# A change to a kernel

A Trainium2 kernel in Tile. Each change is traced through the code before it is run; then its result is given, and at the end why.

## The inputs

From the reference program:

~~~python
D_MODEL = 1024
BATCH = 1
SEQ = 256
DEPTH = 2
N_MIXERS = 2
PLE_DIM = 256
FFN_HIDDEN = ((8 * D_MODEL // 3 + 255) // 256) * 256
DA_HEADS = 8
DA_HEAD_DIM = D_MODEL // (2 * DA_HEADS)
Q_BLOCK = 128
NA_HEADS = 16
NA_HEAD_DIM = D_MODEL // NA_HEADS
GRID_W = 64
NA_KR = 8
NA_KC = 16
NORM_EPS = 1e-6
SUBLN_EPS = 1e-5
DEPTH_2 = 1
N_META = 16
D_MIX = D_MODEL
HEAD_DIM = 64
D_ATTN = D_MIX // 2
N_ATTN_HEADS = D_ATTN // HEAD_DIM
D_CONV = D_MIX - D_ATTN
N_CONV_GROUPS = D_CONV // HEAD_DIM
CONV_WIDTH = 3
D_FF = 4 * D_MODEL
EPS = 1e-5
NEG_INF = -1e30
D_IN_PROJ = 3 * D_ATTN + N_ATTN_HEADS + 3 * D_CONV
_drawn_inputs = setup_inputs
def setup_inputs(seed=0):
    out = dict(first_inputs(seed))
    for name, value in second_inputs(seed + 1).items():
        if name != "x":
            out[name + "_2"] = value
    return out
def setup_inputs(seed=0):
    import zlib
    import numpy as np
    out = dict(_drawn_inputs(seed))
    spreads = {}
    factors = {'norm_ple': 4.416,
     'da_lambda_k1': 8.0,
     'da_lambda_q2': 8.0,
     'out_norm_g_2': 3.834,
     'norm_mlp_g_2': 3.586,
     'final_norm_g_2': 2.697}
    for name, (base, spread) in spreads.items():
        noise = np.random.default_rng([zlib.crc32(name.encode()), seed]).standard_normal(out[name].shape)
        drawn = base * np.exp(spread * noise) if base else spread * noise
        out[name] = __import__('jax').numpy.asarray(drawn.astype(out[name].dtype))
    for name, factor in factors.items():
        out[name] = (out[name] * factor).astype(out[name].dtype)
    return out
~~~

## The kernel

This version passes the check below. Parts that the changes do not touch are left out, as marked.

~~~python
from contextlib import ExitStack
import concourse.bass as bass
import concourse.tile as tile
from concourse import mybir
from concourse._compat import with_exitstack
F32 = mybir.dt.float32
F32R = mybir.dt.float32r
AF = mybir.ActivationFunctionType
ALU = mybir.AluOpType
AX = mybir.AxisListType
PSUM = bass.MemoryType.PSUM
D = 1024
T = 256
NK = 8
FH = 2816
NFB = FH // 128
NMETA = 16
L2 = T + NMETA
NHALF = 313
RAWB = 8
HB = 6
LA = HB - 2
VEC = {}
def _vec_layout():
    o = 0
    for name, n in (
        ("nmix0", 8), ("nmix1", 8), ("nffn0", 8), ("nffn1", 8), ("nple0", 8), ("nple1", 8),
        ("nfin", 8), ("nmix2", 8), ("nmlp2", 8), ("nfin2", 8), ("subln", 1), ("bq", 8), ("bk", 8),
        ("ong", 8), ("cw", 12), ("bf", 1), ("lam", 4),
    ):
        VEC[name] = (o, n)
        o += n
    return o
NVEC = _vec_layout()
C_ID, C_DIST, C_MASK, C_IND, NCST = 0, 128, 640, 1184, 1186
class WeightStream:
    def __init__(self, nc, W, rawp, hp):
        self.nc, self.W, self.rawp, self.hp = nc, W, rawp, hp
        self.plan = []
        self.raw, self.parts = {}, {}
        self.ndma = self.nconv = 0
    def load_to(self, n):
        while self.ndma < min(n, NHALF):
            j = self.ndma
            t = self.rawp.tile([128, 1024], F32, tag="raw", name=f"raw{j}")
            self.nc.sync.dma_start(out=t, in_=self.W[j])
            self.raw[j] = t
            self.ndma += 1
    def conv_to(self, n):
        nc = self.nc
        while self.nconv < min(n, NHALF):
            j = self.nconv
            self.load_to(j + 1)
            raw = self.raw.pop(j)
            hi = self.hp.tile([128, 1024], F32R, tag="whi", name=f"whi{j}")
            lo = self.hp.tile([128, 1024], F32R, tag="wlo", name=f"wlo{j}")
            nc.scalar.copy(out=hi, in_=raw)
            nc.vector.tensor_tensor(out=lo, in0=raw, in1=hi.bitcast(F32), op=ALU.subtract)
            self.parts[j] = (hi, lo)
            self.nconv += 1
            self.load_to(self.nconv + RAWB)
    def take(self, src, n=1):
        i = len(self.plan)
        j, s = divmod(i, 8)
        assert s + n <= 8
        for q in range(n):
            name, layer, r, c = src
            self.plan.append((name, layer, r, c + 128 * q))
        self.conv_to(j + 1 + LA)
        for old in [q for q in self.parts if q < j]:
            del self.parts[old]
        hi, lo = self.parts[j]
        return hi[:, 128 * s:128 * (s + n)], lo[:, 128 * s:128 * (s + n)]
@with_exitstack
def tile_two_block_transformer(
    ctx: ExitStack,
    tc: tile.TileContext,
    W: bass.AP,
# ... lines 79 to 86 left out
):
    nc = tc.nc
    pe, act, dve, pool = nc.tensor, nc.scalar, nc.vector, nc.gpsimd
    rawp = ctx.enter_context(tc.tile_pool(name="rawp", bufs=RAWB))
    hp = ctx.enter_context(tc.tile_pool(name="hp", bufs=HB))
    cp = ctx.enter_context(tc.tile_pool(name="cp", bufs=1))
    xp = ctx.enter_context(tc.tile_pool(name="xp", bufs=2))
    tp = ctx.enter_context(tc.tile_pool(name="tp", bufs=3))
    mmp = ctx.enter_context(tc.tile_pool(name="mmp", bufs=5, space=PSUM))
    axp = ctx.enter_context(tc.tile_pool(name="axp", bufs=3, space=PSUM))
    ws = WeightStream(nc, W, rawp, hp)
    def mm_bank(name="mm"):
        return mmp.tile([128, 512], F32, tag="mm", name=name)
    def aux_bank(name="aux"):
        return axp.tile([128, 512], F32, tag="aux", name=name)
    def tmp(tag, n=T, dt=F32, bufs=None):
        return tp.tile([128, n], dt, tag=tag, name=tag, **({"bufs": bufs} if bufs else {}))
    ctx.enter_context(tc.manual_schedule())
    pin = cp.tile([128, 2, 2, T], F32, name="pin")
    nc.sync.dma_start(out=pin[:, 0], in_=pT[0])
    ws.load_to(2)
    vec = cp.tile([128, NVEC], F32, name="vec")
    nc.sync.dma_start(out=vec, in_=vecs)
    h = [cp.tile([128, T], F32, name=f"h{k}") for k in range(NK)]
    for k in range(NK):
        nc.sync.dma_start(out=h[k], in_=xT[k])
    cs = cp.tile([128, C_DIST], F32, name="cs")
    nc.sync.dma_start(out=cs, in_=cst[:, :C_DIST])
    ws.load_to(5)
    ind = cp.tile([128, 2], F32, name="ind")
    nc.sync.dma_start(out=ind, in_=cst[:, C_IND:C_IND + 2])
    nc.sync.dma_start(out=pin[:, 1], in_=pT[1])
    meta = cp.tile([128, NK, NMETA], F32, name="meta")
    nc.sync.dma_start(out=meta, in_=metaT)
    ws.load_to(RAWB)
    ident = cs[:, C_ID:C_ID + 128]
    ones = cp.tile([128, 128], F32, name="ones")
    dve.memset(ones, 1.0)
    onesn = cp.tile([128, 2], F32, name="onesn")
    dve.memset(onesn, 1.0 / D)
    mhalf = cp.tile([128, 8], F32, name="mhalf")
    pool.memset(mhalf, -0.5)
    def V(name, k=0):
        o, n = VEC[name]
        return vec[:, o + k:o + k + 1]
    def mm3(ps, w, x, start, stop):
        wh, wl = w
        xh, xl = x
        pe.matmul(out=ps, lhsT=wh, rhs=xh, start=start, stop=False)
        pe.matmul(out=ps, lhsT=wl, rhs=xh, start=False, stop=False)
        pe.matmul(out=ps, lhsT=wh, rhs=xl, start=False, stop=stop)
    def gemm_steps(nk, cols, src, rhs, evict, first=4, n=T):
        nm = len(cols)
        groups = [list(range(min(first, nm)))] + [[m] for m in range(first, nm)]
        for g in groups:
            banks = {m: mm_bank(f"mm{m}") for m in g}
            for k in range(nk):
                for m in g:
                    def step(k=k, m=m, banks=banks):
                        name, layer, c = src(cols[m])
                        mm3(banks[m][:, :n], ws.take((name, layer, 128 * k, c)), rhs(k),
                            k == 0, k == nk - 1)
                        if k == nk - 1:
                            evict(m, banks[m])
                    yield step
    def run(steps, hooks=None):
        for i, s in enumerate(steps):
            s()
            if hooks and i in hooks:
                hooks[i]()
    class Norm:
        def __init__(self, g, eps, last=False):
            self.g, self.eps = g, eps
            self.acc = tmp("acc", bufs=2)
            self.x = {}
            self.last = last
        def block(self, k):
            if not self.last:
                self.x[k] = split_scaled(h[k], V(self.g, k), f"x{k}")
            self.sumsq(k)
        def sumsq(self, k):
            if k == 0:
                act.activation(out=self.acc, in_=h[k], func=AF.Square)
            else:
                sq = tmp("sq", bufs=2)
                act.activation(out=sq, in_=h[k], func=AF.Square)
                dve.tensor_tensor(out=self.acc, in0=self.acc, in1=sq, op=ALU.add)
        def col(self):
            self.r = col_rstd(self.acc, self.eps)
            self.dg = diag(self.r)
        def bcast(self):
            ps = bcast_mm(self.dg)
            self.rb = cp.tile([128, T], F32, tag="rb", name="rb", bufs=2)
            act.copy(out=self.rb, in_=ps[:, :T])
            return ps
        def rhs(self, k):
            return self.x[k]
    def split_scaled(src, gcol, tag, n=T):
        xh = xp.tile([128, L2], F32R, tag=f"h{tag}", name=f"h{tag}")
        xl = xp.tile([128, L2], F32R, tag=f"l{tag}", name=f"l{tag}")
        split_into(xh[:, :n], xl[:, :n], src, gcol)
        return xh[:, :n], xl[:, :n]
    def split_into(xh, xl, src, gcol):
        act.activation(out=xh, in_=src, func=AF.Copy, scale=gcol)
        dve.scalar_tensor_tensor(out=xl, in0=src, scalar=gcol, in1=xh.bitcast(F32),
                                 op0=ALU.mult, op1=ALU.subtract)
    def col_ms(acc):
        ps = aux_bank("colps")
        for tb in range(2):
            pe.matmul(out=ps[:, 2 * tb:2 * tb + 2], lhsT=acc[:, 128 * tb:128 * tb + 128],
                      rhs=onesn, start=True, stop=True)
        return ps[:, 0:4:2]
    def rpow(m, n=2, tag="rc"):
        r = cp.tile([128, 8], F32, tag=tag, name=tag, bufs=4)
        pool.tensor_tensor(out=r[:, :n], in0=m[:, :n], in1=mhalf[:, :n], op=ALU.pow)
        return r
    def col_rstd(acc, eps):
        ms = col_ms(acc)
        m = cp.tile([128, 8], F32, tag="mc", name="mc", bufs=4)
        dve.tensor_scalar(out=m[:, :2], in0=ms, scalar1=eps, scalar2=None, op0=ALU.add)
        return rpow(m)
    def diag(r):
        dg = tmp("dg", bufs=2)
        for tb in range(2):
            dve.tensor_scalar(out=dg[:, 128 * tb:128 * tb + 128], in0=ident,
                              scalar1=r[:, tb:tb + 1], scalar2=None, op0=ALU.mult)
        return dg
    def bcast_mm(dg):
        ps = aux_bank("bps")
        for tb in range(2):
            s = slice(128 * tb, 128 * tb + 128)
            pe.matmul(out=ps[:, s], lhsT=ones, rhs=dg[:, s], start=True, stop=True)
        return ps
    def transpose(out, in_):
        k = in_.shape[0]
        pe.transpose(out=out, in_=in_, identity=ident[:k, :k])
    proj = [cp.tile([128, T], F32, name=f"proj{k}") for k in range(NK)]
    def ple_proj(i):
        ph = tp.tile([128, 2, T], F32R, tag="ph", name="ph", bufs=1)
        pl = tp.tile([128, 2, T], F32R, tag="pl", name="pl", bufs=1)
        act.copy(out=ph, in_=pin[:, i])
        dve.tensor_tensor(out=pl, in0=pin[:, i], in1=ph.bitcast(F32), op=ALU.subtract)
        def evict(m, ps):
            act.copy(out=proj[m], in_=ps[:, :T])
        run(gemm_steps(2, range(8), lambda c: ("ple_w_proj", i, 128 * c),
                       lambda k: (ph[:, k], pl[:, k]), evict, first=1))
    def ffn(i, nm, nxt):
        with ExitStack() as es:
            fp = es.enter_context(tc.tile_pool(name=f"ffn{i}", bufs=1))
# ... lines 236 to 238 left out
            def evict(m, ps):
                w, b = order[m]
                if w == "ffn_w_gate":
                    g1 = tmp("t1")
                    dve.tensor_tensor(out=g1, in0=ps[:, :T], in1=nm.rb, op=ALU.mult)
                    s = tmp("t2")
                    act.activation(out=s, in_=g1, func=AF.Silu)
                    st[b] = s
                else:
                    hd = tmp("t3")
                    dve.tensor_tensor(out=hd, in0=ps[:, :T], in1=st.pop(b), op=ALU.mult)
                    hh = fp.tile([128, T], F32R, name=f"hh{b}")
                    hl = fp.tile([128, T], F32R, name=f"hl{b}")
                    act.copy(out=hh, in_=hd)
                    dve.tensor_tensor(out=hl, in0=hd, in1=hh.bitcast(F32), op=ALU.subtract)
                    hid[b] = (hh, hl)
            run(gemm_steps(NK, order, lambda c: (c[0], i, 128 * c[1]), nm.rhs, evict),
                {9: nm.col, 19: nm.bcast})
            def evict2(m, ps):
                t = tmp("t1")
                dve.tensor_tensor(out=t, in0=ps[:, :T], in1=nm.rb, op=ALU.mult)
                dve.tensor_tensor(out=h[m], in0=h[m], in1=t, op=ALU.add)
                nxt.block(m)
            run(gemm_steps(NFB, range(NK), lambda c: ("ffn_w_down", i, 128 * c),
                           lambda k: hid[k], evict2))
    def ple(i, nm, nxt):
        def evict(m, ps):
            g1 = tmp("t1")
            dve.tensor_tensor(out=g1, in0=ps[:, :T], in1=nm.rb, op=ALU.mult)
            s = tmp("t2")
            act.activation(out=s, in_=g1, func=AF.Sigmoid)
            t = tmp("t3")
            dve.tensor_tensor(out=t, in0=s, in1=proj[m], op=ALU.mult)
            dve.tensor_tensor(out=h[m], in0=h[m], in1=t, op=ALU.add)
            nxt.block(m)
        run(gemm_steps(NK, range(NK), lambda c: ("ple_w_gate", i, 128 * c), nm.rhs, evict),
            {9: nm.col, 19: nm.bcast})
    def out_proj(name, layer, parts, nxt):
        def evict(m, ps):
            dve.tensor_tensor(out=h[m], in0=ps[:, :T], in1=h[m], op=ALU.add)
            nxt.block(m)
        return gemm_steps(NK, range(NK), lambda c: (name, layer, 128 * c),
                          lambda k: parts[k], evict)
    def take_n(it, n):
        for _ in range(n):
            s = next(it, None)
            if s is None:
                return
            s()
    def v_natural(name, nm, evict):
        banks = [[mm_bank(f"v{tb}{n}") for n in range(2)] for tb in range(2)]
        for k in range(NK):
            xh, xl = nm.rhs(k)
            for n in range(2):
                wh, wl = ws.take((name, 0, 128 * k, 2 * D + 512 * n), 4)
                for tb in range(2):
                    s = slice(128 * tb, 128 * tb + 128)
                    ps = banks[tb][n]
                    pe.matmul(out=ps, lhsT=xh[:, s], rhs=wh, start=(k == 0), stop=False)
                    pe.matmul(out=ps, lhsT=xh[:, s], rhs=wl, start=False, stop=False)
                    pe.matmul(out=ps, lhsT=xl[:, s], rhs=wh, start=False, stop=(k == NK - 1))
            if k == 2:
                nm.col()
# ... lines 302 to 306 left out
    def diff_attention(nm, nxt):
        with ExitStack() as es:
            ap = es.enter_context(tc.tile_pool(name="da", bufs=3))
            dist = ap.tile([128, 2, T], F32, name="dist", bufs=1)
# ... lines 311 to 313 left out
            lp = ap.tile([128, 2], F32, name="lp", bufs=1)
            dve.tensor_tensor(out=lp, in0=vec[:, o0:o0 + 2], in1=vec[:, o0 + 2:o0 + 4], op=ALU.mult)
            lps = aux_bank("lps")
            pe.matmul(out=lps[:, :2], lhsT=ones, rhs=lp, start=True, stop=True)
            le = ap.tile([128, 2], F32, name="le", bufs=1)
            act.activation(out=le, in_=lps[:, :2], func=AF.Exp)
            lam = ap.tile([128, 1], F32, name="lam", bufs=1)
            lam_init = 0.8 - 0.6 * 1.0
            dve.tensor_scalar(out=lam, in0=le[:, 0:1], scalar1=le[:, 1:2], scalar2=lam_init,
                              op0=ALU.subtract, op1=ALU.add)
            sub8 = ap.tile([128, 1], F32, name="sub8", bufs=1)
            dve.tensor_scalar(out=sub8, in0=V("subln"), scalar1=1.0 - lam_init, scalar2=None,
                              op0=ALU.mult)
            vt = [ap.tile([128, D], F32, name=f"v{tb}", bufs=1) for tb in range(2)]
            def evict_v(tb, n, ps):
                act.activation(out=vt[tb][:, 512 * n:512 * n + 512], in_=ps, func=AF.Copy,
                               scale=nm.r[:, tb:tb + 1])
            v_natural("da_w_qkv", nm, evict_v)
            rb8 = ap.tile([128, T], F32, name="rb8", bufs=1)
            act.mul(out=rb8, in_=nm.rb, mul=-0.125)
            S = {}
            def project(i):
                qt = ap.tile([128, T], F32, tag="q", name="q")
                kt = ap.tile([128, T], F32, tag="k", name="k")
                def evict(m, ps):
                    dve.tensor_tensor(out=(qt, kt)[m], in0=ps[:, :T], in1=(rb8, nm.rb)[m],
                                      op=ALU.mult)
                run(gemm_steps(NK, range(2), lambda c: ("da_w_qkv", 0, D * c + 128 * i), nm.rhs,
                               evict, first=1))
                S[i] = dict(q=qt, k=kt)
            def scores(i):
                s = S[i]
                bt = ap.tile([128, 2, T], F32, tag="bt", name="bt", bufs=2)
                act.mul(out=bt, in_=dist, mul=2.0 ** -(i + 1))
                mn = ap.tile([128, 4], F32, tag="mn", name="mn")
                sm = ap.tile([128, 4], F32, tag="sm", name="sm")
# ... lines 350 to 356 left out
                for qb in range(2):
                    e = ap.tile([128, 2, T], F32, tag="e", name="e", bufs=4)
# ... lines 359 to 368 left out
            def combine(i):
                s = S[i]
                rc = ap.tile([128, 4], F32, tag="rcp", name="rcp")
                dve.reciprocal(out=rc, in_=s["sm"])
                c1 = ap.tile([128, 2], F32, tag="c1", name="c1")
                dve.tensor_scalar(out=c1, in0=rc[:, 1:4:2], scalar1=lam, scalar2=None, op0=ALU.mult)
                s["a"] = []
                for qb in range(2):
                    e = s["e"][qb]
                    act.activation(out=e[:, 1], in_=e[:, 1], func=AF.Copy, scale=c1[:, qb:qb + 1])
                    a = ap.tile([128, T], F32, tag="a", name="a", bufs=4)
# ... lines 380 to 382 left out
            def trans(i):
                s = S[i]
                ps = aux_bank("T")
                for qb in range(2):
                    for kb in range(2):
                        transpose(ps[:, kb * T + 128 * qb:kb * T + 128 * qb + 128],
                                  s["a"][qb][:, 128 * kb:128 * kb + 128])
                aT = ap.tile([128, 2, T], F32, tag="aT", name="aT", bufs=2)
                act.copy(out=aT, in_=ps.rearrange("p (a b) -> p a b", a=2))
                s["aT"] = aT
            def av(i):
# ... lines 394 to 401 left out
                ss = ap.tile([128, 2], F32, tag="ss", name="ss")
# ... lines 403 to 407 left out
                m = ap.tile([128, 2], F32, tag="ms", name="ms")
# ... lines 409 to 411 left out
                on = ap.tile([128, T], F32, tag="on", name="on", bufs=2)
# ... lines 413 to 418 left out
            def outT_(i):
                s = S.pop(i)
                ps = aux_bank("oT")
                for qb in range(2):
                    sl = slice(128 * qb, 128 * qb + 128)
                    transpose(ps[:, sl], s["on"][:, sl])
                o[i] = split_scaled(ps[:, :T], sub8, f"x{i}")
            wo = out_proj("da_w_o", 0, o, nxt)
            H = 8
# ... lines 428 to 443 left out
    def nbr_attention(nm, nxt):
        with ExitStack() as es:
            ap = es.enter_context(tc.tile_pool(name="na", bufs=3))
            vt = [ap.tile([128, D], F32, name=f"v{tb}", bufs=1) for tb in range(2)]
            bv = ap.tile([128, D], F32, name="bv", bufs=1)
            nc.sync.dma_start(out=bv, in_=bvb)
            bias = {}
            def load_bias(hd):
                b = ap.tile([128, 2, T], F32, tag="nb", name="nb", bufs=4)
                nc.sync.dma_start(out=b, in_=nab[hd])
                bias[hd] = b
            for hd in range(2):
                load_bias(hd)
            bq8 = ap.tile([128, NK], F32, name="bq8", bufs=1)
# ... lines 458 to 460 left out
            def evict_v(tb, n, ps):
                sl = slice(512 * n, 512 * n + 512)
                dve.scalar_tensor_tensor(out=vt[tb][:, sl], in0=ps, scalar=nm.r[:, tb:tb + 1],
                                         in1=bv[:, sl], op0=ALU.mult, op1=ALU.add)
            v_natural("na_w_qkv", nm, evict_v)
            S = {}
            def project(j):
                qt = ap.tile([128, T], F32, tag="q", name="q")
                kt = ap.tile([128, T], F32, tag="k", name="k")
                def evict(m, ps):
                    t = tmp("t1")
                    dve.tensor_tensor(out=t, in0=ps[:, :T], in1=nm.rb, op=ALU.mult)
                    if m == 0:
                        act.activation(out=qt, in_=t, func=AF.Identity, scale=0.125,
                                       bias=bq8[:, j:j + 1])
                    else:
                        act.activation(out=kt, in_=t, func=AF.Identity, bias=V("bk", j))
# ... lines 478 to 483 left out
            def scores(j):
                s = S[j]
                mx = ap.tile([128, 4], F32, tag="mn", name="mx")
                nx = ap.tile([128, 4], F32, tag="nx", name="nx")
                sm = ap.tile([128, 4], F32, tag="sm", name="sm")
                rc = ap.tile([128, 4], F32, tag="rcp", name="rcp")
                for hh in range(2):
                    b = bias.pop(2 * j + hh)
                    ps = aux_bank("sc")
                    e = ap.tile([128, 2, T], F32, tag="e", name="e", bufs=4)
# ... lines 494 to 512 left out
            def combine(j):
                s = S[j]
                dve.reciprocal(out=s["rc"], in_=s["sm"])
                for hh in range(2):
                    e = s["e"][hh]
                    for qb in range(2):
                        c = 2 * hh + qb
                        dve.tensor_scalar(out=e[:, qb], in0=e[:, qb], scalar1=s["rc"][:, c:c + 1],
                                          scalar2=None, op0=ALU.mult)
            def trans(j):
                s = S[j]
                s["aT"] = {}
                for hh in range(2):
                    ps = aux_bank("T")
                    for qb in range(2):
                        for kb in range(2):
                            transpose(ps[:, kb * T + 128 * qb:kb * T + 128 * qb + 128],
                                      s["e"][hh][:, qb, 128 * kb:128 * kb + 128])
                    aT = ap.tile([128, 2, T], F32, tag="aT", name="aT", bufs=4)
                    act.copy(out=aT, in_=ps.rearrange("p (a b) -> p a b", a=2))
                    s["aT"][hh] = aT
            o = {}
            def av(j):
                s = S.pop(j)
                ps = aux_bank("av")
                for hh in range(2):
# ... lines 539 to 542 left out
                xh = xp.tile([128, L2], F32R, tag=f"hx{j}", name=f"hx{j}")
                xl = xp.tile([128, L2], F32R, tag=f"lx{j}", name=f"lx{j}")
                act.copy(out=xh[:, :T], in_=ps[:, :T])
                dve.tensor_tensor(out=xl[:, :T], in0=ps[:, :T], in1=xh[:, :T].bitcast(F32),
                                  op=ALU.subtract)
                o[j] = (xh[:, :T], xl[:, :T])
            wo = out_proj("na_w_o", 0, o, nxt)
            H = 8
            for i in range(H + 2):
                if i < H:
                    project(i)
                else:
                    take_n(wo, (12, 12)[i - H])
                if 0 <= i - 2 < H:
# ... lines 557 to 564 left out
    class Norm2(Norm):
        def __init__(self):
            super().__init__("nfin", 1e-6)
            self.acc2 = tmp("acc2", bufs=1)
            self.gg = cp.tile([128, NK], F32, name="gg")
            o1, o2 = VEC["nfin"][0], VEC["nmix2"][0]
            dve.tensor_tensor(out=self.gg, in0=vec[:, o1:o1 + NK], in1=vec[:, o2:o2 + NK],
                              op=ALU.mult)
            for k in range(NK):
                xh = xp.tile([128, L2], F32R, tag=f"hx{k}", name=f"hx{k}")
                xl = xp.tile([128, L2], F32R, tag=f"lx{k}", name=f"lx{k}")
                split_into(xh[:, :NMETA], xl[:, :NMETA], meta[:, k], V("nmix2", k))
                self.x[k] = (xh, xl)
            accm = tmp("accm", 128, bufs=1)
            dve.memset(accm, 0.0)
            mq = tmp("mq", 128, bufs=1)
            act.activation(out=mq, in_=meta.rearrange("p k t -> p (k t)"), func=AF.Square)
            dve.tensor_reduce(out=accm[:, :NMETA], in_=mq.rearrange("p (k t) -> p t k", k=NK),
                              axis=AX.X, op=ALU.add)
            ps = aux_bank("colm")
            pe.matmul(out=ps[:, :2], lhsT=accm, rhs=onesn, start=True, stop=True)
            m = cp.tile([128, 8], F32, tag="mc", name="mcm", bufs=4)
            dve.tensor_scalar(out=m[:, :1], in0=ps[:, 0:1], scalar1=1e-5, scalar2=None, op0=ALU.add)
            r = rpow(m, 1)
            dg = tmp("dg", bufs=2)
            dve.tensor_scalar(out=dg[:, :128], in0=ident, scalar1=r[:, 0:1], scalar2=None,
                              op0=ALU.mult)
            ps = aux_bank("bm")
            pe.matmul(out=ps[:, :128], lhsT=ones, rhs=dg[:, :128], start=True, stop=True)
            self.R = cp.tile([128, L2], F32, name="R")
            act.copy(out=self.R[:, :NMETA], in_=ps[:, :NMETA])
        def block(self, k):
            xh, xl = self.x[k]
            split_into(xh[:, NMETA:], xl[:, NMETA:], h[k], self.gg[:, k:k + 1])
            self.sumsq(k)
            sq = self.acc2 if k == 0 else tmp("sq", bufs=2)
            act.activation(out=sq, in_=h[k], func=AF.Square, scale=V("nfin", k))
            if k:
                dve.tensor_tensor(out=self.acc2, in0=self.acc2, in1=sq, op=ALU.add)
        def col(self):
            self.r = col_rstd(self.acc, self.eps)
            ms2 = col_ms(self.acc2)
            m = cp.tile([128, 8], F32, tag="mc", name="mc2", bufs=4)
            dve.tensor_tensor(out=m[:, :2], in0=ms2, in1=self.r[:, :2], op=ALU.mult)
            dve.tensor_tensor(out=m[:, :2], in0=m[:, :2], in1=self.r[:, :2], op=ALU.mult)
            dve.tensor_scalar(out=m[:, :2], in0=m[:, :2], scalar1=1e-5, scalar2=None, op0=ALU.add)
            r2 = rpow(m)
            dve.tensor_tensor(out=r2[:, :2], in0=r2[:, :2], in1=self.r[:, :2], op=ALU.mult)
            self.dg = diag(r2)
            self.dg1 = diag(self.r)
        def bcast(self):
            ps = bcast_mm(self.dg)
            act.copy(out=self.R[:, NMETA:], in_=ps[:, :T])
            ps = bcast_mm(self.dg1)
            self.rb = cp.tile([128, T], F32, tag="rb", name="rb1", bufs=2)
            act.copy(out=self.rb, in_=ps[:, :T])
    def mixer2(nm, nxt):
        with ExitStack() as es:
            ap = es.enter_context(tc.tile_pool(name="fa", bufs=2))
            mask = ap.tile([128, 2, L2], F32, name="mask", bufs=1)
            nc.sync.dma_start(out=mask, in_=cst[:, C_MASK:C_MASK + 2 * L2].rearrange(
                "p (a b) -> p a b", a=2))
            R8 = ap.tile([128, T], F32, name="R8", bufs=1)
            R2 = ap.tile([128, L2], F32, name="R2", bufs=1)
            cum = ap.tile([32, L2], F32, name="cum", bufs=1)
            cumq = ap.tile([128, 2, 8], F32, name="cumq", bufs=1)
            S = {j: {} for j in range(4)}
            o = {}
            QK = {"k": 512, "q": 0, "v": 1024, "f": 1536, "b": 1544, "c": 2056, "u": 2568}
            def after_bcast():
                nm.bcast()
                act.mul(out=R8, in_=nm.R[:, NMETA:], mul=-0.125)
                act.activation(out=R2, in_=nm.R, func=AF.Square)
            def gate(ps):
                def t(nm_):
                    return ap.tile([32, L2], F32, tag=nm_, name=nm_, bufs=1)
                z, e, w, w2, acc = t("fz"), t("fe"), t("fw"), t("fw2"), t("facc")
                dve.tensor_tensor(out=z, in0=ps[:32, :L2], in1=nm.R[:32], op=ALU.mult)
                dve.tensor_scalar(out=z, in0=z, scalar1=V("bf")[:32], scalar2=None, op0=ALU.add)
                dve.tensor_scalar(out=e, in0=z, scalar1=-1.0, scalar2=None, op0=ALU.mult)
                dve.tensor_tensor(out=e, in0=e, in1=z, op=ALU.min)
                act.activation(out=e, in_=e, func=AF.Exp)
                dve.tensor_scalar(out=w, in0=e, scalar1=2.0, scalar2=None, op0=ALU.add)
                dve.reciprocal(out=w, in_=w)
                dve.tensor_tensor(out=w, in0=w, in1=e, op=ALU.mult)
                dve.tensor_tensor(out=w2, in0=w, in1=w, op=ALU.mult)
                dve.tensor_scalar(out=acc, in0=w2, scalar1=1.0 / 15, scalar2=1.0 / 13,
                                  op0=ALU.mult, op1=ALU.add)
                for c in (11, 9, 7, 5, 3, 1):
                    dve.tensor_tensor(out=acc, in0=acc, in1=w2, op=ALU.mult)
                    dve.tensor_scalar(out=acc, in0=acc, scalar1=1.0 / c, scalar2=None, op0=ALU.add)
                dve.scalar_tensor_tensor(out=acc, in0=acc, scalar=2.0, in1=w, op0=ALU.mult,
                                         op1=ALU.mult)
                dve.scalar_tensor_tensor(out=acc, in0=z, scalar=0.0, in1=acc, op0=ALU.min,
                                         op1=ALU.subtract)
                dve.memset(w, 1.0)
                dve.tensor_tensor_scan(out=cum, data0=w, data1=acc, initial=0.0, op0=ALU.mult,
                                       op1=ALU.add)
            def cum_cols():
                ps = aux_bank("cq")
                for qb in range(2):
                    c0 = NMETA + 128 * qb
                    pe.transpose(out=ps[:, 32 * qb:32 * qb + 32], in_=cum[:, c0:c0 + 128],
                                 identity=ident[:32, :32])
                dve.tensor_copy(out=cumq, in_=ps[:, :64].rearrange("p (a b) -> p a b", a=2)[:, :, :8])
            def evict_qkv(what, j, ps):
# ... lines 671 to 673 left out
                elif what == "k":
                    s["k"] = ap.tile([128, L2], F32, tag="k", name="k")
                    dve.tensor_tensor(out=s["k"], in0=ps[:, :L2], in1=nm.R, op=ALU.mult)
                elif what == "q":
                    s["q"] = ap.tile([128, T], F32, tag="q", name="q")
                    dve.tensor_tensor(out=s["q"], in0=ps[:, NMETA:L2], in1=R8, op=ALU.mult)
                else:
                    s["vT"] = ap.tile([128, L2], F32, tag="vT", name="vT")
                    dve.tensor_tensor(out=s["vT"], in0=ps[:, :L2], in1=nm.R, op=ALU.mult)
            def rhs_all(k):
                xh, xl = nm.x[k]
                return xh, xl
            def src(c):
                what, j = c
                return ("w_in_2", 0, (QK[what] + 128 * j) if what != "f" else -1)
            def project(items, first, hooks=None):
                run(gemm_steps(NK, items, src, rhs_all,
                               lambda m, ps: evict_qkv(items[m][0], items[m][1], ps),
                               first=first, n=L2), hooks)
            def v_trans(j):
                s = S[j]
                ps = aux_bank("vt")
                for i, (a, b) in enumerate(((16, 144), (144, 272), (0, 16))):
                    pe.transpose(out=ps[:b - a, 128 * i:128 * i + 128], in_=s["vT"][:, a:b],
                                 identity=ident)
                v = ap.tile([128, 3, 128], F32, tag="v", name="v")
                act.copy(out=v[:, :2], in_=ps[:, :256].rearrange("p (a b) -> p a b", a=2))
                act.copy(out=v[:16, 2], in_=ps[:16, 256:384])
                s["v"] = v
            def scores(j):
                s = S[j]
                mn = ap.tile([128, 4], F32, tag="mn", name="mn")
                s["sm"] = ap.tile([128, 4], F32, tag="sm", name="sm")
                s["e"] = {}
                for hh in range(2):
# ... lines 709 to 720 left out
                    for qb in range(2):
# ... lines 722 to 724 left out
                        dk = ap.tile([128, L2], F32, tag="dk", name="dk", bufs=3)
# ... lines 726 to 728 left out
                        e = ap.tile([128, L2], F32, tag="e", name="e", bufs=6)
# ... lines 730 to 735 left out
            def trans(j):
# ... lines 737 to 739 left out
                for hh in range(2):
# ... lines 741 to 747 left out
                    aT = ap.tile([128, 384], F32, tag="aT", name="aT", bufs=3)
                    act.copy(out=aT, in_=ps[:, :384])
                    s["aT"][hh] = aT
                am = ap.tile([16, 512], F32, tag="am", name="am", bufs=1)
                act.copy(out=am, in_=pm[:16])
                s["am"] = am
            def av(j):
# ... lines 755 to 770 left out
                rs = ap.tile([128, 4, 1], F32, tag="rs", name="rs")
                dve.reciprocal(out=rs[:, :, 0], in_=s["sm"])
                on = ap.tile([128, 4, 64], F32, tag="on", name="on")
# ... lines 774 to 777 left out
                ss = ap.tile([128, 4], F32, tag="ss", name="ss")
# ... lines 779 to 782 left out
                r = ap.tile([128, 4, 1], F32, tag="rr", name="rr")
# ... lines 784 to 786 left out
            def out_trans(j):
                on = S[j]["on"].rearrange("p a b -> p (a b)")
                ps = aux_bank("oT")
                for qb in range(2):
                    sl = slice(128 * qb, 128 * qb + 128)
                    transpose(ps[:, sl], on[:, sl])
                o[j] = split_scaled(ps[:, :T], V("ong", j), f"x{j}")
            C = {}
            def evict_conv(what, j, ps):
                if what == "c":
                    C["cu"] = ap.tile([128, L2], F32, tag="cu", name="cu")
                    dve.tensor_tensor(out=C["cu"], in0=ps[:, :L2], in1=R2, op=ALU.mult)
                elif what == "u":
                    cu = C["cu"]
                    dve.tensor_tensor(out=cu, in0=ps[:, :L2], in1=cu, op=ALU.mult)
                    y = ap.tile([128, T], F32, tag="y", name="y")
                    act.activation(out=y, in_=cu[:, 14:14 + T], func=AF.Copy, scale=V("cw", j))
                    for kk in (1, 2):
                        dve.scalar_tensor_tensor(out=y, in0=cu[:, 14 + kk:14 + kk + T],
                                                 scalar=V("cw", 4 * kk + j), in1=y, op0=ALU.mult,
                                                 op1=ALU.add)
                    C["y"] = y
                else:
                    y = C["y"]
                    bR = tmp("t1")
                    dve.tensor_tensor(out=bR, in0=ps[:, NMETA:L2], in1=nm.R[:, NMETA:], op=ALU.mult)
                    dve.tensor_tensor(out=y, in0=y, in1=bR, op=ALU.mult)
                    sq = tmp("sq", bufs=2)
                    act.activation(out=sq, in_=y, func=AF.Square)
                    C[j] = (y, sq)
            def conv(j, mid=None):
                items = [("c", j), ("u", j), ("b", j)]
                run(gemm_steps(NK, items, src, rhs_all,
                               lambda m, ps: evict_conv(items[m][0], j, ps), first=1, n=L2), mid)
            def conv_norm(j):
                y, sq = C[j]
                ps = aux_bank("cg")
                for tb in range(2):
                    pe.matmul(out=ps[:, 2 * tb:2 * tb + 2], lhsT=sq[:, 128 * tb:128 * tb + 128],
                              rhs=ind, start=True, stop=True)
                m = ap.tile([128, 4], F32, tag="cm", name="cm")
                dve.tensor_scalar(out=m, in0=ps[:, :4], scalar1=1e-5, scalar2=None, op0=ALU.add)
                r = ap.tile([128, 4, 1], F32, tag="cr", name="cr")
                pool.tensor_tensor(out=r[:, :, 0], in0=m, in1=mhalf[:, :4], op=ALU.pow)
                re = ap.tile([128, 4, 64], F32, tag="cre", name="cre")
                dve.tensor_copy(out=re, in_=r.to_broadcast([128, 4, 64]))
                C["re", j] = re
            def conv_out(j):
                y, _ = C.pop(j)
                re = C.pop(("re", j)).rearrange("p a b -> p (a b)")
                ps = aux_bank("cT")
                for tb in range(2):
                    sl = slice(128 * tb, 128 * tb + 128)
                    transpose(ps[:, sl], re[:, sl])
                dve.tensor_tensor(out=y, in0=y, in1=ps[:, :T], op=ALU.mult)
                o[4 + j] = split_scaled(y, V("ong", 4 + j), f"x{4 + j}")
            project([("f", 0), ("k", 0), ("q", 0), ("v", 0)], 4, {9: nm.col, 21: after_bcast})
            for k in range(NK):
                dve.scalar_tensor_tensor(out=h[k], in0=h[k], scalar=V("nfin", k), in1=nm.rb,
                                         op0=ALU.mult, op1=ALU.mult)
            project([("k", 1), ("q", 1), ("v", 1)], 1, {7: lambda: v_trans(0)})
            cum_cols()
            scores(0)
            project([("k", 2), ("q", 2), ("v", 2)], 1, {7: lambda: v_trans(1)})
            trans(0)
            scores(1)
            av(0)
            project([("k", 3), ("q", 3), ("v", 3)], 1, {7: lambda: v_trans(2)})
            out_trans(0)
            trans(1)
            scores(2)
            av(1)
            conv(0, {7: lambda: v_trans(3)})
            out_trans(1)
            trans(2)
            scores(3)
            av(2)
            conv(1, {7: lambda: conv_norm(0), 15: lambda: conv_out(0)})
            out_trans(2)
            trans(3)
            conv(2, {1: lambda: av(3), 7: lambda: conv_norm(1), 11: lambda: out_trans(3),
                     15: lambda: conv_out(1)})
            conv(3, {7: lambda: conv_norm(2), 15: lambda: conv_out(2)})
            wo = out_proj("w_out_2", 0, o, nxt)
            take_n(wo, 6)
# ... lines 872 to 875 left out
    def ff2(nm, nxt):
        with ExitStack() as es:
            fp = es.enter_context(tc.tile_pool(name="ff", bufs=1))
            r2b = fp.tile([128, T], F32, name="r2b")
            hid = {}
            def bc():
                ps = nm.bcast()
                act.activation(out=r2b, in_=ps[:, :T], func=AF.Square)
            for half in range(2):
                def evict(m, ps):
                    rl = tmp("t2")
                    act.activation(out=rl, in_=ps[:, :T], func=AF.Relu)
                    sq = tmp("t1")
                    dve.tensor_tensor(out=sq, in0=rl, in1=rl, op=ALU.mult)
                    hh = fp.tile([128, T], F32R, tag=f"hh{m}", name=f"hh{m}")
                    hl = fp.tile([128, T], F32R, tag=f"hl{m}", name=f"hl{m}")
                    act.copy(out=hh, in_=sq)
                    dve.tensor_tensor(out=hl, in0=sq, in1=hh.bitcast(F32), op=ALU.subtract)
                    hid[m] = (hh, hl)
                run(gemm_steps(NK, range(16), lambda c: ("w_ff1_2", 0, 2048 * half + 128 * c),
                               nm.rhs, evict), None if half else {9: nm.col, 19: bc})
                def evict2(m, ps):
                    t = tmp("t1")
                    dve.tensor_tensor(out=t, in0=ps[:, :T], in1=r2b, op=ALU.mult)
                    dve.tensor_tensor(out=h[m], in0=h[m], in1=t, op=ALU.add)
                    if half:
                        nxt.block(m)
                run(gemm_steps2(16, half, hid, evict2))
    def gemm_steps2(nk, half, hid, evict):
        groups = [list(range(4))] + [[m] for m in range(4, NK)]
        for g in groups:
            banks = {m: mm_bank(f"mm{m}") for m in g}
            for k in range(nk):
                for m in g:
                    def step(k=k, m=m, banks=banks):
                        mm3(banks[m][:, :T], ws.take(("w_ff2_2", 0, 2048 * half + 128 * k, 128 * m)),
                            hid[k], k == 0, k == nk - 1)
                        if k == nk - 1:
                            evict(m, banks[m])
                    yield step
    ple_proj(0)
    n = Norm("nmix0", 1e-6)
    for k in range(NK):
        n.block(k)
    nf = Norm("nffn0", 1e-6)
    diff_attention(n, nf)
    npl = Norm("nple0", 1e-6)
    ffn(0, nf, npl)
    n = Norm("nmix1", 1e-6)
    ple(0, npl, n)
    nf = Norm("nffn1", 1e-6)
    nbr_attention(n, nf)
    npl = Norm("nple1", 1e-6)
    ffn(1, nf, npl)
    ple_proj(1)
    n2 = Norm2()
    ple(1, npl, n2)
    nm = Norm("nmlp2", 1e-5)
    mixer2(n2, nm)
    fin = Norm("nfin2", 1e-5, last=True)
    ff2(nm, fin)
    fin.col()
    fin.bcast()
    for k in range(NK):
        y = tmp("t1")
        dve.scalar_tensor_tensor(out=y, in0=h[k], scalar=V("nfin2", k), in1=fin.rb, op0=ALU.mult,
                                 op1=ALU.mult)
        nc.sync.dma_start(out=outT[k], in_=y)
    assert len(ws.plan) == 8 * NHALF, len(ws.plan)
    return ws.plan
def _consts(np):
    c = np.zeros((128, NCST), np.float32)
# ... lines 948 to 950 left out
    for qb in range(2):
        c[:, C_DIST + T * qb:C_DIST + T * qb + T] = np.abs(128 * qb + p - kk)
        key = np.arange(L2)[None, :]
        c[:, C_MASK + L2 * qb:C_MASK + L2 * qb + L2] = np.where(
            key <= NMETA + 128 * qb + p, 0.0, 1e30)
    c[:64, C_IND] = 1.0 / 64
    c[64:, C_IND + 1] = 1.0 / 64
    return c
def _layout(inp, np):
    f = {k: np.asarray(v) for k, v in inp.items()}
    def cols(a):
        return a.reshape(-1, 128).T
    vec = np.zeros((128, NVEC), np.float32)
    def put(name, a):
        o, n = VEC[name]
        vec[:a.shape[0], o:o + n] = a
# ... lines 967 to 993 left out
    p = f["p"][:, 0].transpose(0, 2, 1).reshape(2, 2, 128, T).transpose(0, 2, 1, 3)
    meta = f["meta_tokens_2"].T.reshape(NK, 128, NMETA).transpose(1, 0, 2)
    bvb = np.broadcast_to(f["na_b_qkv"][0, 2 * D:][None], (128, D))
    return dict(xT=x, pT=p, metaT=meta, vecs=vec, bvb=bvb, nab=nab, cst=_consts(np))
def _weights(inp, plan, np):
    f = {}
    out = np.zeros((NHALF, 128, 1024), np.float32)
    for i, (name, layer, r, c) in enumerate(plan):
        if name not in f:
# ... lines 1003 to 1005 left out
        if c < 0:
            out[j, :, 128 * s:128 * s + 8] = w[r:r + 128, 1536:1544]
        else:
            out[j, :, 128 * s:128 * s + 128] = w[r:r + 128, c:c + 128]
    return out
def kernel(**inputs):
# ... lines 1012 to 1014 left out
    lay = {k: np.ascontiguousarray(v) for k, v in _layout(inputs, np).items()}
    nc = bacc.Bacc("TRN2", target_bir_lowering=False, num_devices=1)
    shapes = [("W", (NHALF, 128, 1024))] + [(k, v.shape) for k, v in lay.items()]
    args = [nc.dram_tensor(f"in_{k}", s, F32, kind="ExternalInput").ap() for k, s in shapes]
    args.append(nc.dram_tensor("out_0", (NK, 128, T), F32, kind="ExternalOutput").ap())
# ... lines 1020 to 1027 left out
~~~

## The check

Each version is built for the chip and then run in the instruction-level simulator with its race detector on. The run must end, and the outputs must be finite and agree with the reference within bounds. A version can fail by a data race, a semaphore race, a deadlock, NaN or inf, wrong values, a read of memory that it has not written, or a refusal by the build. The simulator fills memory that was never written with NaN and refuses most reads of bytes that still belong to an earlier tile. Tile gives a tile its slot at its first write; tiles of one tag take their slots in the order in which the code first writes them, while other ready work may be reordered; a deadlock over slots is found when the kernel is built.

## Change 1, to the kernel above

~~~diff
--- before.py
+++ after.py
@@ -18,7 +18,7 @@
 L2 = T + NMETA
 NHALF = 313
 RAWB = 8
-HB = 6
+HB = 5
 LA = HB - 2
 VEC = {}
 def _vec_layout():
@@ -38,7 +38,8 @@
         self.nc, self.W, self.rawp, self.hp = nc, W, rawp, hp
         self.plan = []
         self.raw, self.parts = {}, {}
-        self.ndma = self.nconv = 0
+        self.ndma = self.nconv = self.nhi = 0
+        self.later = []
     def load_to(self, n):
         while self.ndma < min(n, NHALF):
             j = self.ndma
@@ -48,17 +49,29 @@
             self.ndma += 1
     def conv_to(self, n):
         nc = self.nc
-        while self.nconv < min(n, NHALF):
-            j = self.nconv
-            self.load_to(j + 1)
+        for j in range(self.nconv, min(n, NHALF)):
+            self.hi_to(j + 2)
             raw = self.raw.pop(j)
-            hi = self.hp.tile([128, 1024], F32R, tag="whi", name=f"whi{j}")
+            hi = self.parts[j]
             lo = self.hp.tile([128, 1024], F32R, tag="wlo", name=f"wlo{j}")
-            nc.scalar.copy(out=hi, in_=raw)
             nc.vector.tensor_tensor(out=lo, in0=raw, in1=hi.bitcast(F32), op=ALU.subtract)
             self.parts[j] = (hi, lo)
             self.nconv += 1
             self.load_to(self.nconv + RAWB)
+    def hi_to(self, n):
+        for j in range(self.nhi, min(n, NHALF)):
+            self.load_to(j + 1)
+            hi = self.hp.tile([128, 1024], F32R, tag="whi", name=f"whi{j}", bufs=HB + 1)
+            self.nc.scalar.copy(out=hi, in_=self.raw[j])
+            self.parts[j] = hi
+            self.nhi += 1
+    def defer(self, fn, keep=3):
+        while len(self.later) > keep:
+            self.later.pop(0)()
+        self.later.append(fn)
+    def flush(self):
+        while self.later:
+            self.later.pop(0)()
     def take(self, src, n=1):
         i = len(self.plan)
         j, s = divmod(i, 8)
@@ -66,7 +79,9 @@
         for q in range(n):
             name, layer, r, c = src
             self.plan.append((name, layer, r, c + 128 * q))
-        self.conv_to(j + 1 + LA)
+        if s == 0:
+            self.conv_to(j + 1 + LA)
+            self.flush()
         for old in [q for q in self.parts if q < j]:
             del self.parts[old]
         hi, lo = self.parts[j]
@@ -162,7 +177,7 @@
             self.last = last
         def block(self, k):
             if not self.last:
-                self.x[k] = split_scaled(h[k], V(self.g, k), f"x{k}")
+                self.x[k] = split_scaled(h[k], V(self.g, k), f"x{k}", later=True)
             self.sumsq(k)
         def sumsq(self, k):
             if k == 0:
@@ -170,8 +185,10 @@
             else:
                 sq = tmp("sq", bufs=2)
                 act.activation(out=sq, in_=h[k], func=AF.Square)
-                dve.tensor_tensor(out=self.acc, in0=self.acc, in1=sq, op=ALU.add)
+                ws.defer(lambda: dve.tensor_tensor(
+                    out=self.acc, in0=self.acc, in1=sq, op=ALU.add))
         def col(self):
+            ws.flush()
             self.r = col_rstd(self.acc, self.eps)
             self.dg = diag(self.r)
         def bcast(self):
@@ -181,15 +198,20 @@
             return ps
         def rhs(self, k):
             return self.x[k]
-    def split_scaled(src, gcol, tag, n=T):
+    def split_scaled(src, gcol, tag, n=T, later=False):
         xh = xp.tile([128, L2], F32R, tag=f"h{tag}", name=f"h{tag}")
         xl = xp.tile([128, L2], F32R, tag=f"l{tag}", name=f"l{tag}")
-        split_into(xh[:, :n], xl[:, :n], src, gcol)
+        split_into(xh[:, :n], xl[:, :n], src, gcol, later)
         return xh[:, :n], xl[:, :n]
-    def split_into(xh, xl, src, gcol):
+    def split_into(xh, xl, src, gcol, later=False):
         act.activation(out=xh, in_=src, func=AF.Copy, scale=gcol)
-        dve.scalar_tensor_tensor(out=xl, in0=src, scalar=gcol, in1=xh.bitcast(F32),
-                                 op0=ALU.mult, op1=ALU.subtract)
+        def lo():
+            dve.scalar_tensor_tensor(out=xl, in0=src, scalar=gcol, in1=xh.bitcast(F32),
+                                     op0=ALU.mult, op1=ALU.subtract)
+        if later:
+            ws.defer(lo)
+        else:
+            lo()
     def col_ms(acc):
         ps = aux_bank("colps")
         for tb in range(2):
@@ -250,7 +272,8 @@
                     hh = fp.tile([128, T], F32R, name=f"hh{b}")
                     hl = fp.tile([128, T], F32R, name=f"hl{b}")
                     act.copy(out=hh, in_=hd)
-                    dve.tensor_tensor(out=hl, in0=hd, in1=hh.bitcast(F32), op=ALU.subtract)
+                    ws.defer(lambda: dve.tensor_tensor(
+                        out=hl, in0=hd, in1=hh.bitcast(F32), op=ALU.subtract))
                     hid[b] = (hh, hl)
             run(gemm_steps(NK, order, lambda c: (c[0], i, 128 * c[1]), nm.rhs, evict),
                 {9: nm.col, 19: nm.bcast})
@@ -595,13 +618,15 @@
             act.copy(out=self.R[:, :NMETA], in_=ps[:, :NMETA])
         def block(self, k):
             xh, xl = self.x[k]
-            split_into(xh[:, NMETA:], xl[:, NMETA:], h[k], self.gg[:, k:k + 1])
+            split_into(xh[:, NMETA:], xl[:, NMETA:], h[k], self.gg[:, k:k + 1], later=True)
             self.sumsq(k)
-            sq = self.acc2 if k == 0 else tmp("sq", bufs=2)
+            sq = self.acc2 if k == 0 else tmp("sq2", bufs=2)
             act.activation(out=sq, in_=h[k], func=AF.Square, scale=V("nfin", k))
             if k:
-                dve.tensor_tensor(out=self.acc2, in0=self.acc2, in1=sq, op=ALU.add)
+                ws.defer(lambda: dve.tensor_tensor(
+                    out=self.acc2, in0=self.acc2, in1=sq, op=ALU.add))
         def col(self):
+            ws.flush()
             self.r = col_rstd(self.acc, self.eps)
             ms2 = col_ms(self.acc2)
             m = cp.tile([128, 8], F32, tag="mc", name="mc2", bufs=4)
@@ -890,7 +915,8 @@
                     hh = fp.tile([128, T], F32R, tag=f"hh{m}", name=f"hh{m}")
                     hl = fp.tile([128, T], F32R, tag=f"hl{m}", name=f"hl{m}")
                     act.copy(out=hh, in_=sq)
-                    dve.tensor_tensor(out=hl, in0=sq, in1=hh.bitcast(F32), op=ALU.subtract)
+                    ws.defer(lambda: dve.tensor_tensor(
+                        out=hl, in0=sq, in1=hh.bitcast(F32), op=ALU.subtract), 1)
                     hid[m] = (hh, hl)
                 run(gemm_steps(NK, range(16), lambda c: ("w_ff1_2", 0, 2048 * half + 128 * c),
                                nm.rhs, evict), None if half else {9: nm.col, 19: bc})
@@ -917,6 +943,7 @@
     n = Norm("nmix0", 1e-6)
     for k in range(NK):
         n.block(k)
+        ws.flush()
     nf = Norm("nffn0", 1e-6)
     diff_attention(n, nf)
     npl = Norm("nple0", 1e-6)
@@ -934,6 +961,7 @@
     mixer2(n2, nm)
     fin = Norm("nfin2", 1e-5, last=True)
     ff2(nm, fin)
+    ws.flush()
     fin.col()
     fin.bcast()
     for k in range(NK):
~~~

### Trace

1. The hunks in order.
- `HB` 6 to 5: pool `hp` has 5 slots per tag, `LA` = 3.
- New fields `nhi` and `later`.
- `conv_to` emits only the `wlo` subtract; `hi_to` emits the `whi` copy one half ahead, `bufs=HB + 1` = 6; `defer` and `flush` queue closures.
- `take` converts and flushes only when `s == 0`.
- `Norm.block` defers the `xl` write (tags `lx{k}`, 2 slots); `sumsq` defers the add into `acc` that reads `sq` (2 slots); `col` flushes first.
- `split_scaled` and `split_into` gain `later`.
- `ffn` evict defers the `hl{b}` write that reads `hd` (tag `t3`, 3 slots).
- `Norm2.block` defers `xl[:, NMETA:]` and the `acc2` add, new tag `sq2` (2 slots); `Norm2.col` flushes.
- `ff2` evict defers the `hl{m}` write that reads `sq` (tag `t1`, 3 slots), `keep` = 1.
- A flush after each first `n.block(k)` and one before `fin.col()`.

2. Weight slots. At `take` with j=0, s=0, `conv_to(4)` writes lo 0..3 and hi 0..4. At j=1 it writes lo 4, hi 5. At j=2 it writes lo 5 into the slot of lo 0 and hi 6 into the slot of hi 0. Half 0 was read by matmuls emitted before half 1 began, and hi 0 also by the lo 0 subtract, emitted earlier still. In general lo j+3 replaces lo j-2 and hi j+4 replaces hi j-2, both finished in emission order. At the end `min(n, NHALF)` stops both at 312. `parts[j]` is a pair by the time `take` unpacks it, since `nconv` = j+4 > j.

3. Does every half begin with a `take` at s=0? With n=1 each i occurs. With n=4, `assert s + n <= 8` keeps a take inside one half, so the next half starts at s=0. No conversion is skipped.

4. Raw slots. After converting j, `load_to(j + 1 + 8)` loads raw j+8 into the slot of raw j, whose readers (hi j, lo j) are already emitted. `hi_to(j + 2)` reads `self.raw[j+1]`, loaded and not yet popped. Space: `hp` goes from 12 to 11 tiles of 4 KiB, `sq2` adds 2 KiB, so the total shrinks. `hp.tile(..., bufs=)` is the form `cp.tile` already takes.

5. Closures bind `sq`, `hd`, `hh`, `hl`, `src` as locals of one call each, so each keeps its own tiles. The question for every deferred write is whether a read of its output is emitted before the flush.

6. `ffn` down projection. `order` is left out; the evict logic implies 44 columns, gate and up per block. The first group is 32 takes, then 8 per column, 352 in all. `hl{21}` is deferred after the last take. The down gemm reads `hid[21]` at step 84 of its first group; a take with s=0 falls within any 8 consecutive takes. At most one `hd` is pending across an evict gap of 8 takes or more, within the 3 `t3` slots. In the first group the four evicts come on consecutive steps, with at most two up columns.

7. `ff2`. Evicts m=0..3 come on steps 28..31. Each takes two `t1`... only one: `rl` is `t2`, `sq` is `t1`. With `keep` = 1: m=0 queues A; m=1 queues B; m=2 writes `sq` into the third slot, then `len` 2 > 1 pops A; m=3 needs the slot of m=0, whose reader A is now emitted. `hid[15]` is read at step 60 of `gemm_steps2`, long after a flush. The read in `mm3(banks, ws.take(...), hid[k])` is emitted after `take` returns, so the flush precedes it.

8. `Norm.block` and `sq` (2 slots). In a gemm with `first=4`, blocks 0..3 are evicted on consecutive steps, possibly with no flush between. Block 0: queue [lo0], `acc` written directly. Block 1: [lo0, lo1], sq1 written, [lo0, lo1, add1]. Block 2: `len` 3 is not above 3, so [.., lo2] makes 4; sq2 takes the second slot; defer pops lo0, giving [lo1, add1, lo2, add2]. Block 3: defer of lo3 pops lo1, giving [add1, lo2, add2, lo3]. Then sq3 is written: it needs the slot of sq1, and add1 is still queued, emitted only by the next defer.

9. Is a flush emitted between? The offset of the take counter decides it. `ple_proj(0)`: 16 takes. `v_natural`: 8·2·4 = 64. Eight `project` calls: 128. `out_proj` starts at 208 ≡ 0 mod 8, interleaved through left-out lines, with takes only from `wo` by then. Its steps 28..31 have s = 4..7, so no flush occurs among blocks 0..3. The `ffn` down gemm: 272 + 352 = 624 ≡ 0, evicts at steps 84..87, s = 4..7. `ple`: start 800 ≡ 0, steps 28..31. The pattern of step 8 therefore stands in every such gemm.

10. Does it deadlock? The write of sq3 on ScalarE waits for the release of sq1, which needs add1 on VectorE. add1 depends on the `acc` square and sq1, both earlier on ScalarE, so by data alone there is no cycle. On VectorE, add1 is emitted right after, behind lo1 and the `h[3]` update, none of which wait for sq3. On ScalarE sq3 simply waits; on VectorE add1 runs. Even with strict emission order per engine under `tc.manual_schedule()`, no cycle forms. How `manual_schedule` treats an allocation whose release is emitted later is not settled here.

11. `fin` with `last=True`: queue add1, add2, then sq3 needs the slot of sq1 with add1 still queued until the flush at the next s=0 take. In `ff2`'s evict2, block 3's `t` ops precede sq3. The flush follows `conv_to`, which emits hi copy (ScalarE, behind sq3) and lo j+3 (VectorE), and only then add1. lo j+3 reads hi j+3, copied one half earlier, ahead of sq3. The one-half lead of `hi_to` closes this cycle. Offset check: add1, add2, add3 stay queued as `len` never exceeds 3; the lo slot j-2 waits only on earlier matmuls.

12. `Norm2.block`, three defers per block after block 0. Block 1: [lo0, lo1, a1, b1]. Block 2: lo2 pops lo0; sq written in slot two; a2 pops lo1; sq2-tag slot two; b2 pops a1. Block 3: lo3 pops b1, so both slots are released before their rewrite.

13. Reads of `xl`. lo7 is deferred after the last take of a gemm whose total is a multiple of 8, so the next gemm's first take has s=0 and flushes. In `v_natural`, `nm.rhs(k)` only returns handles; the matmuls follow the take. lo reads `h[k]` before any later update of it. `mixer2` rescales `h[k]` after its first `project`, which flushed. In `nbr_attention` no pending lo reads a tile of a closed pool; `ffn`'s `hl` writes flush inside the pool.

14. Weighing. Each deferred write is emitted before its first reader. The riskiest access is the sq3 write at `fin`, whose slot release is emitted after it; `self.hi_to(j + 2)` keeps the VectorE path to add1 free of sq3. A build-time slot deadlock under the manual schedule remains possible if allocation follows emission strictly; the forecast is a pass with moderate confidence.

Verdict before the run: it passes the check (chance of passing: 57 in 100).

### Result

The version passed the check.

## Why change 1 passed

A near version deadlocked:

~~~text
DeadlockException: Deadlock detected!
Tile raw264_10705 (needed by I-10706, InstDMACopy from kernel.py::47) is waiting for a slot of tag 'raw' of pool 'rawp' (bufs=8); all of that tag's slots are held by raw256_10371, raw257_10412, raw258_10451, raw259_10490, raw260_10538, raw261_10570, raw262_10610, raw263_10646.
Tile t1_10695 (needed by I-10696, InstTensorTensor from kernel.py::914) is waiting for a slot of tag 't1' (without tag= or offset=, a tile's tag is its name) of pool 'tp' (bufs=3); all of that tag's slots are held by t1_10665, t1_10675, t1_10685.
If the tiles on a line above must be live at the same time, raise bufs= for their tag or give some of them another tag.
[cut]
~~~

From that version to this one:

~~~diff
--- before.py
+++ after.py
@@ -66,6 +66,6 @@
             self.parts[j] = hi
             self.nhi += 1
-    def defer(self, fn):
-        while len(self.later) > 3:
+    def defer(self, fn, keep=3):
+        while len(self.later) > keep:
             self.later.pop(0)()
         self.later.append(fn)
@@ -917,5 +917,5 @@
                     act.copy(out=hh, in_=sq)
                     ws.defer(lambda: dve.tensor_tensor(
-                        out=hl, in0=sq, in1=hh.bitcast(F32), op=ALU.subtract))
+                        out=hl, in0=sq, in1=hh.bitcast(F32), op=ALU.subtract), 1)
                     hid[m] = (hh, hl)
                 run(gemm_steps(NK, range(16), lambda c: ("w_ff1_2", 0, 2048 * half + 128 * c),
~~~

The tightest place is the `evict` of the `w_ff1_2` gemm in `ff2`. `gemm_steps` with `first=4` evicts m=0..3 on steps 28..31. Each evict writes a new `sq = tmp("t1")` with a VectorE `tensor_tensor`, and tag `t1` has 3 slots. The last reader of each `sq` is the deferred `hl` subtract, also on VectorE.

The rule comes from the code and the message: a slot is freed only after its tile's last reader has run, so under `tc.manual_schedule()` that reader must not stand behind the write that needs the slot on the same engine. With `keep` = 1, the defer at m=2 finds 2 closures and pops the subtract of m=0, so the fourth `sq` finds a slot released.

The near version pops only above 3. At m=3 three subtracts are still queued, and the fourth write is emitted ahead of all of them. The message matches: `t1_10695`, an `InstTensorTensor`, waits on `t1_10665`, `t1_10675`, `t1_10685`. Its line 914 is the `sq` write, three lines above the `act.copy(out=hh, in_=sq)` at line 917 of the diff, and the three holders are the `sq` tiles of m=0..2. The `raw264_10705` wait is likely a consequence, since the `wlo` subtract that frees `raw256_10371` comes later on VectorE. That build gives no program.

The late release of tag `sq` differs: its write is on ScalarE and its reader on VectorE. This version was not run on a chip.

The trace in hindsight. The forecast was right. Step 7 decided it, with the pop at m=2; steps 10 and 11 closed the `sq` slot.

The counts of step 9 stand: the 16, 64 and 128 takes sum to 208, and `out_proj`'s 64 give 272.

Steps 6 and 9 rested on left-out lines (`order`, the interleaving of `wo`); step 13 assumed gemm totals through them. The pass settles the doubt of steps 10 and 14: the build accepts a release emitted after the waiting write when the two are on different engines and no cycle forms.

To carry over. When the last reader of a pooled tile is deferred through a queue under `tc.manual_schedule()`, run the consecutive evictions by hand and check that the reader is emitted before the same engine's write that needs the slot again, given the tag's `bufs`, and that no cycle forms when the two are on different engines.
